# A change to a kernel

A Trainium2 kernel in raw Bass. Each change is traced through the code before it is run; then its result is given, and at the end why.

## The inputs

From the reference program:

~~~python
D_MODEL = 1024
BATCH = 1
SEQ = 256
DEPTH = 2
ROPE_THETA = 500000.0
NORM_EPS = 1e-6
QBLOCK = 128
N_BRANCH = 3
MLA_HEADS = 8
MLA_NOPE = 64
MLA_ROPE = 32
MLA_V = 64
MLA_Q_RANK = 384
MLA_KV_RANK = 256
HEAD_DIM = 64
PARTIAL_ROT_DIM = HEAD_DIM // 4
DIL_CONFIGS = ((128, 1), (512, 4), (2048, 16))
DIL_GROUPS = len(DIL_CONFIGS)
DIL_HEADS = 6
DIFF_HEADS = 4
D_FF = 2816
CONV_WIDTH = 3
GATE_COLS = N_BRANCH * D_MODEL
MLA_COLS = MLA_Q_RANK + MLA_KV_RANK + MLA_ROPE
DIL_COLS = DIL_GROUPS * 3 * DIL_HEADS * HEAD_DIM
DIFF_COLS = 3 * DIFF_HEADS * 2 * HEAD_DIM
IN_COLS = GATE_COLS + MLA_COLS + DIL_COLS + DIFF_COLS
SPLITS = [GATE_COLS, GATE_COLS + MLA_COLS, GATE_COLS + MLA_COLS + DIL_COLS]
MLA_OUT = MLA_HEADS * MLA_V
DIL_OUT = DIL_HEADS * HEAD_DIM
DIFF_OUT = DIFF_HEADS * 2 * HEAD_DIM
kernel_name = 'hybrid_mla_dilated_diff_encoder'
_drawn_inputs = setup_inputs
def setup_inputs(seed: int = 0) -> dict:
    key = jax.random.key(seed)
    ks = jax.random.split(key, 24)
    f32 = jnp.float32
    def nrm(k, shape, scale):
        return jax.random.normal(k, shape, f32) * scale
    def gain(k, n):
        return 1.0 + 0.02 * jax.random.normal(k, (DEPTH, n), f32)
    x = jax.random.normal(ks[0], (BATCH, SEQ, D_MODEL), f32)
    positions = jnp.arange(SEQ, dtype=jnp.int32)[None, :] + jax.random.randint(ks[1], (BATCH, 1), 0, 1024, dtype=jnp.int32)
    return {
        'x': x,
        'positions': positions,
        'attn_pre_norm': gain(ks[2], D_MODEL),
        'w_in': nrm(ks[3], (DEPTH, D_MODEL, IN_COLS), D_MODEL ** -0.5),
        'mla_q_norm': gain(ks[4], MLA_Q_RANK),
        'mla_w_uq': nrm(ks[5], (DEPTH, MLA_Q_RANK, MLA_HEADS * (MLA_NOPE + MLA_ROPE)), MLA_Q_RANK ** -0.5),
        'mla_kv_norm': gain(ks[6], MLA_KV_RANK),
        'mla_w_ukv': nrm(ks[7], (DEPTH, MLA_KV_RANK, MLA_HEADS * (MLA_NOPE + MLA_V)), MLA_KV_RANK ** -0.5),
        'diff_lambda': nrm(ks[8], (DEPTH, 4, HEAD_DIM), 0.1),
        'diff_subln': gain(ks[9], 2 * HEAD_DIM),
        'w_branch_mla': nrm(ks[10], (DEPTH, MLA_OUT, D_MODEL), MLA_OUT ** -0.5),
        'w_branch_dil': nrm(ks[11], (DEPTH, DIL_OUT, D_MODEL), DIL_OUT ** -0.5),
        'w_branch_diff': nrm(ks[12], (DEPTH, DIFF_OUT, D_MODEL), DIFF_OUT ** -0.5),
        'w_out': nrm(ks[13], (DEPTH, D_MODEL, D_MODEL), D_MODEL ** -0.5),
        'attn_post_norm': gain(ks[14], D_MODEL),
        'ffn_pre_norm': gain(ks[15], D_MODEL),
        'w_up': nrm(ks[16], (DEPTH, D_MODEL, 2 * D_FF), D_MODEL ** -0.5),
        'ffn_conv': nrm(ks[17], (DEPTH, CONV_WIDTH, 2 * D_FF), CONV_WIDTH ** -0.5),
        'w_down': nrm(ks[18], (DEPTH, D_FF, D_MODEL), D_FF ** -0.5),
        'ffn_post_norm': gain(ks[19], D_MODEL),
    }
def setup_inputs(seed=0):
    import zlib
    import numpy as np
    out = dict(_drawn_inputs(seed))
    spreads = {}
    factors = {'mla_q_norm': 8.0,
     'mla_kv_norm': 8.0,
     'ffn_post_norm': 3.623,
     'diff_lambda': 3.863,
     'diff_subln': 8.0}
    for name, (base, spread) in spreads.items():
        noise = np.random.default_rng([zlib.crc32(name.encode()), seed]).standard_normal(out[name].shape)
        drawn = base * np.exp(spread * noise) if base else spread * noise
        out[name] = __import__('jax').numpy.asarray(drawn.astype(out[name].dtype))
    for name, factor in factors.items():
        out[name] = (out[name] * factor).astype(out[name].dtype)
    return out
~~~

## The kernel

This version passes the check below. Parts that the changes do not touch are left out, as marked.

~~~python
from contextlib import ExitStack
import math
import numpy as np
import concourse.bass as bass
from concourse import mybir
F32 = mybir.dt.float32
F32R = mybir.dt.float32r
BF16 = mybir.dt.bfloat16
I32 = mybir.dt.int32
ALU = mybir.AluOpType
ACT = mybir.ActivationFunctionType
AX = mybir.AxisListType
P = 128
D = 1024
SEQ = 256
DEPTH = 2
NT = SEQ // P
# ... lines 18 to 30 left out
MLA_SCALE = float(QK_M) ** -0.5
SCALE = float(HD) ** -0.5
MASKED = -(2.0 ** 100)
NB = 4
X_START = 4
BASE = 1
# ... lines 37 to 43 stand in the diff
    for c in range(2):
        pieces += [("mla", c, k, 4, 336) for k in (0, 4)]
    pieces += [("diff", 0, k, 4, 512) for k in (0, 4)]
    pieces += [("diff", 1, 0, 4, 512), ("uq", 0, 0, 3, 384), ("diff", 1, 4, 4, 512), ("uq", 1, 0, 3, 384)]
    pieces += [("diff", 2, 0, 4, 512), ("ukv", 0, 0, 2, 512), ("diff", 2, 4, 4, 512), ("ukv", 1, 0, 2, 512)]
    for c in range(9):
# ... lines 50 to 57 left out
    for u in range(NU + 1):
        if u < NU:
            pieces += [("up", 2 * u, 0, 8, 256), ("up", 2 * u + 1, 0, 8, 256)]
        if u > 0:
            pieces += [("down", u - 1, 0, 2, 1024)]
    return pieces
PIECES = plan_pieces()
NPIECE = len(PIECES)
# ... lines 66 to 72 stand in the diff
    if kind in ("uq", "ukv") or (k0 + nk == 8 and ((kind == "diff" and c < 2) or (kind == "dil" and c % 3 < 2))):
        return 2
    return 0
PAIRS = 14
NPV = 11
LAST_PAIR = [0, 1, 2, 3, 4, 5, 6, 7, 9, 11, 13]
def plan_steps():
# ... lines 80 to 128 left out
    assert not waiting
# ... lines 130 to 134 left out
    while n < PIECES.index(("out", 0, 0, 4, 512)):
        w()
    s.append(("turn", "merged"))
# ... lines 138 to 140 left out
    while n < NPIECE:
# ... lines 142 to 149 left out
assert all(x[0] == "tq" for x in T_ORDER[:N_EARLY])
def plan_tiles():
    tiles, first = [], {}
    for n, (kind, c, k0, nk, cols) in enumerate(PIECES):
        if kind == "up" or (kind == "down" and c > 0):
# ... lines 155 to 158 left out
        halves = max(1, cols // 512) if cols == 1024 else 1
        order = [(h, t) for t in range(NT) for h in range(halves)] if kind == "down" else [(h, t) for h in range(halves) for t in range(NT)]
# ... lines 161 to 164 left out
assert NTILE % NB == 0
BY_DVE = ("bmla", "bdiff", "bdil", "out", "down")
GROUP_END = {}
for _n, _p in enumerate(PIECES):
    if _p[0] == "up" or (_p[0] == "down" and _p[1] < NU - 1):
        continue
    if _p[0] == "down" or _p[2] + _p[3] == K_TOTAL[_p[0]]:
        _m = max(m for m, x in enumerate(TILES) if x[0] == _p[0] and (_p[0] == "down" or x[1] == _p[1]))
        GROUP_END[_m] = _n
NFULL = NTILE - len(GROUP_END)
def completing_piece(m):
    kind, c = TILES[m][0:2]
    return max(n for n, x in enumerate(PIECES) if x[0] == kind and (kind == "down" or x[1] == c))
DONE_ORDER = sorted(range(NTILE), key=lambda m: (completing_piece(m), m))
def full_count(m):
    return sum(1 for x in DONE_ORDER[:DONE_ORDER.index(m) + 1] if x not in GROUP_END)
def emptied(n):
    who = "dve" if TILES[n][0] in BY_DVE else "act"
    if TILES[n][0] in ("out", "down"):
        while n + 1 < NTILE and TILES[n + 1][0] == TILES[n][0]:
            n += 1
    return who, sum(1 for m in DONE_ORDER[:DONE_ORDER.index(n) + 1] if (TILES[m][0] in BY_DVE) == (who == "dve"))
# ... lines 187 to 193 left out
TURN_BANKS = {"attn": [(0, 2), (2, 2), (4, 2), (6, 2)], "merged": [(0, 2), (2, 2), (4, 2), (6, 2)],
              "ffn": [(0, 2), (2, 2), (4, 2), (6, 2)], "latent": [(0, 2), (2, 2), (4, 1)]}
TURN_BEFORE = {"attn": 0, "latent": 4, "merged": 7, "ffn": 11}
# ... lines 197 to 210 left out
def build_trunk(nc, a, out):
    with ExitStack() as ctx:
        def sb(name, shape, dt=F32, scope=ctx):
            return scope.enter_context(nc.sbuf_tensor(name, shape, dt))
        def sem(name):
            return ctx.enter_context(nc.semaphore(name))
        sb("pad_512", [P, 96])
# ... lines 218 to 226 stand in the diff
        cosT = sb("cosT", [P, NT, 16])
        sinT = sb("sinT", [P, NT, 16])
        par_all = sb("par_all", [P, DEPTH, NPAR])
        small = sb("small", [P, 64])
        rope_a = sb("rope_a", [P, 256])
# ... lines 232 to 239 left out
        with ExitStack() as one:
# ... lines 241 to 255 left out
        with ExitStack() as two:
# ... lines 257 to 260 left out
            merged = sb("merged", [P, NT, D], scope=two)
# ... lines 262 to 264 left out
        with ExitStack() as three:
# ... lines 266 to 269 left out
        with ExitStack() as five:
# ... lines 271 to 280 left out
        with ExitStack() as four:
# ... lines 282 to 293 left out
        def probs_slot(g, part):
            return g % 4 if g < 8 else 2 * (g % 2) + part
        ss = small[:, 0:8]
        inverse_roots = small[:, 8:16]
        mean_eps = small[:, 32:40]
        negmax = small[:, 40:44]
        rowsum = small[:, 44:48]
        rinv = small[:, 48:52]
        rstd_attn = small[:, 52:54]
# ... lines 303 to 309 stand in the diff
        turn_full, turn_hi, turn_emptied = sem("turn_full"), sem("turn_hi"), sem("turn_emptied")
        t_full, t_emptied = sem("t_full"), sem("t_emptied")
        score_full, max_done, exp_done, probs_ready = sem("score_full"), sem("max_done"), sem("exp_done"), sem("probs_ready")
        o_full, o_hi, o_emptied = sem("o_full"), sem("o_hi"), sem("o_emptied")
        diff_rows, diff_hi, diff_lo = sem("diff_rows"), sem("diff_hi"), sem("diff_lo")
        squares, rstd_done = sem("squares"), sem("rstd_done")
        ffn_squares, xn_done = sem("ffn_squares"), sem("xn_done")
        lat_squares, lat_normed = sem("lat_squares"), sem("lat_normed")
        attn_means, latent_means, latent_roots = sem("attn_means"), sem("latent_means"), sem("latent_roots")
        head_means, head_roots = sem("head_means"), sem("head_roots")
        means_ready, roots_ready = sem("means_ready"), sem("roots_ready")
        merged_ready = sem("merged_ready")
        post_squares, x_ready = sem("post_squares"), sem("x_ready")
        conv_mid, conv_done = sem("conv_mid"), sem("conv_done")
        gelu_done, g_ready, g_hi_done, g_lo_done = sem("gelu_done"), sem("g_ready"), sem("g_hi_done"), sem("g_lo_done")
        gain_landed = sem("gain_landed")
        x_landed = sem("x_landed")
        positions_landed, parameters_landed, par_turned = sem("positions_landed"), sem("parameters_landed"), sem("par_turned")
        attn_gain_landed = sem("attn_gain_landed")
        lambda_landed = sem("lambda_landed")
        ident_ready, distance_ready, class_ready, masks_ready = sem("ident_ready"), sem("distance_ready"), sem("class_ready"), sem("masks_ready")
        angles, tables, lam_sums, lam_exps = sem("angles"), sem("tables"), sem("lam_sums"), sem("lam_exps")
        seeded = sem("seeded")
        par_ready, out_landed = sem("par_ready"), sem("out_landed")
        slot_claimed, key_claimed = sem("slot_claimed"), sem("key_claimed")
# ... lines 335 to 339 left out
        def weight_source(l, kind, c, k0, nk, cols):
            if kind in ("mla", "diff", "dil", "gate"):
                c0 = {"mla": MLA0 + 336 * c, "diff": DIFF0 + 512 * c, "dil": DIL0 + 384 * c, "gate": 512 * c}[kind]
                src = a["w_in"]
            elif kind == "uq":
                src, c0 = a["mla_w_uq"], 384 * c
            elif kind == "ukv":
                src, c0 = a["mla_w_ukv"], 512 * c
            elif kind in ("bmla", "bdil", "bdiff"):
                src, c0 = a["w_branch_" + kind[1:]], 0
            elif kind == "out":
                src, c0 = a["w_out"], 512 * c
            elif kind == "up":
                src, c0 = a["w_up"], (c % 2) * D_FF + 256 * (c // 2)
            else:
# ... lines 355 to 363 stand in the diff
            return cols.rearrange("p (r j) -> p r j", r=4)
        def own_order2(cols):
            return cols.rearrange("p (c j r) -> p c r j", c=2, r=4)
        def by_class2(cols):
            return cols.rearrange("p (c r j) -> p c r j", c=2, r=4)
        def class_rows(dram):
            view = dram[0].rearrange("(j r) d -> r j d", r=4)
# ... lines 371 to 377 stand in the diff
            for t in range(NT):
                for h in range(2):
                    s = slice(h * 512, h * 512 + 512)
                    part, t_of, dst = class_rows(out)[2 * t + r_odd]
                    eng.wait_ge(x_ready, X_START + 8 * DEPTH - 4 + 2 * t + h + 1)
                    eng.dma_start(dst[:, s], x[part, t_of, s]).then_inc(out_landed, 16)
        block = ctx.enter_context(nc.Block())
        @block.sync
        def _(sp):
            for t in range(NT):
                for h in range(2):
# ... lines 389 to 403 stand in the diff
        def _(pool):
            nc.gpsimd.memset(ident[:], 0.0)
            nc.gpsimd.memset(minus_half[:], -0.5)
            nc.gpsimd.memset(half[:], 0.5)
            pool.drain()
# ... lines 409 to 432 left out
            def rope(view, heads, first, half, t):
                step = 16 // half
                xr = view[:, :, first:first + 2 * half].rearrange("p h (s f) -> p h s f", s=2)
                shape = [P, heads, 2, half]
                c = cosT[:, t, ::step].rearrange("p (a b f) -> p a b f", a=1, b=1).broadcast_to(shape)
                s = sinT[:, t, ::step].rearrange("p (a b f) -> p a b f", a=1, b=1).broadcast_to(shape)
# ... lines 439 to 444 left out
                nc.gpsimd.tensor_tensor(xr[:, :, 0, :], ca[:, :, 0, :], sa[:, :, 1, :], ALU.subtract)
                return nc.gpsimd.tensor_tensor(xr[:, :, 1, :], ca[:, :, 1, :], sa[:, :, 0, :], ALU.add)
            for l in range(DEPTH):
# ... lines 448 to 459 left out
                for n in DONE_ORDER:
# ... lines 461 to 476 left out
                    elif kind == "ukv":
                        pool.sem_inc(key_claimed, 1)
# ... lines 479 to 490 left out
        def _(act):
            act.sem_inc(t_emptied, BASE)
# ... lines 493 to 498 left out
            def rope_tables():
                act.wait_ge(angles, 1)
                nc.scalar.activation(sinT[:], ang[:], ACT.Sin)
                nc.scalar.activation(cosT[:], turns[:], ACT.Sin).then_inc(tables, 1)
            def lambda_exps():
# ... lines 504 to 513 stand in the diff
                if n == 0:
                    act.wait_ge(rstd_done, l + 1)
                src = bank[n % NB]
                wait_tile(act, l, n)
                if n in STAGE_OF:
                    s = STAGE_OF[n]
# ... lines 520 to 522 left out
                    if kind == "uq":
                        last = nc.scalar.activation(dst[:, 0:384], src[:, 0:384], ACT.Copy)
                    elif kind == "dil":
                        last = nc.scalar.activation(dst[:, 0:384], src[:, 0:384], ACT.Copy, scale=rstd)
                    elif kind == "diff":
                        last = nc.scalar.activation(dst, src[:], ACT.Copy, scale=rstd)
                    else:
                        kv = src[:].rearrange("p (h w) -> p h w", h=4)
                        nc.scalar.activation(dst[:, 0:384].rearrange("p (h w) -> p h w", h=4)[:, :, 0:NOPE], kv[:, :, 0:NOPE], ACT.Copy)
                        last = nc.scalar.activation(v_mla[:, t, 4 * c:4 * c + 4, :], kv[:, :, NOPE:], ACT.Copy)
                elif kind == "mla":
                    last = nc.scalar.activation(mla_seq[:, t, 336 * c:336 * c + 336], src[:, 0:336], ACT.Copy, scale=rstd)
                elif kind == "diff":
                    last = nc.scalar.activation(v_diff[:, t, :], src[:], ACT.Copy, scale=rstd)
                elif kind == "dil":
                    last = nc.scalar.activation(v_dil[:, t, c // 3, :], src[:, 0:384], ACT.Copy, scale=rstd)
# ... lines 539 to 541 left out
            def empty_t(l, key):
# ... lines 543 to 546 left out
                if what == "tq":
                    kind, c, h, t = TILES[STAGED[i]]
                    rows = slice(t * P, (t + 1) * P)
                    if kind == "uq" or kind == "ukv":
                        dst = (mla_qT if kind == "uq" else mla_kT)[0:QK_M, 4 * c:4 * c + 4, rows]
                        nc.scalar.activation(dst, T_BANK[0:QK_M, :].rearrange("p (h q) -> p h q", h=4), ACT.Copy,
                                             scale=MLA_SCALE if kind == "uq" else 1.0).then_inc(t_emptied, 1)
                    elif kind == "diff":
                        dst = (diff_qT if c == 0 else diff_kT)[:, :, rows]
                        nc.scalar.activation(dst, T_BANK[:].rearrange("p (h q) -> p h q", h=4), ACT.Copy,
                                             scale=SCALE if c == 0 else 1.0).then_inc(t_emptied, 1)
                    else:
                        dst = (dil_qT if c % 3 == 0 else dil_kT)[:, :, c // 3, rows]
                        nc.scalar.activation(dst, T_BANK[:, 0:384].rearrange("p (h q) -> p h q", h=3), ACT.Copy,
                                             scale=SCALE if c % 3 == 0 else 1.0).then_inc(t_emptied, 1)
                elif what == "tp":
                    if i < 16:
                        g, qt, part = i // 2, i % 2, 0
                        freed = g - 4
                    else:
                        pair, qt, part = dil_place(i)
# ... lines 568 to 571 left out
                    slot = probs_slot(g, part)
                    if 8 <= i < 16:
                        nc.scalar.activation(probsT[:, slot, 0:2, :].rearrange("p k (t q) -> p t k q", t=2),
                                             T_BANK[:].rearrange("p (t k q) -> p t k q", t=2, k=2), ACT.Copy).then_inc(t_emptied, 1)
                    else:
                        nc.scalar.activation(probsT[:, slot, :, qt * P:qt * P + P], T_BANK[:].rearrange("p (b q) -> p b q", b=4),
                                             ACT.Copy).then_inc(t_emptied, 1)
                else:
                    nc.scalar.activation(diff_o[:, i, :], T_BANK[:], ACT.Copy, scale=par_all[:, l, G_SUB:G_SUB + 1]).then_inc(t_emptied, 1)
                    act.wait_ge(t_emptied, BASE + l * NTB + (n + 1))
                    nc.scalar.activation(diff_oT[:, 0, :, i * P:i * P + P], diff_o[:, i, :].rearrange("p (h q) -> p h q", h=4),
                                         ACT.Copy).then_inc(diff_hi, 1)
            def empty_turn(l, what):
# ... lines 585 to 588 left out
                for b, (k0, nk) in enumerate(TURN_BANKS[what]):
                    m = TURN_BEFORE[what] + b
                    if what == "attn" and l == 0 and b == 1:
                        split_hi(l, 0)
                    if what == "attn" and l == 0 and b == 3:
                        split_hi(l, 1)
                    act.wait_ge(turn_full, l * NTURN + (m + 1))
                    src = bank[4 + b]
                    if what == "merged":
                        last = nc.scalar.activation(hT_hi[:, k0:k0 + 2, :], src[:].rearrange("p (k q) -> p k q", k=2), ACT.Copy, scale=0.5)
                    else:
                        dst = latT_hi if what == "latent" else hT_hi
                        g0 = {"attn": PRE_A, "ffn": PRE_F, "latent": G_Q}[what]
                        for k in range(nk):
# ... lines 603 to 605 left out
                            last = nc.scalar.activation(col, from_bank, ACT.Copy,
# ... lines 607 to 624 left out
            def pre_scale(l, t):
                act.wait_ge(roots_ready, l * 6 + (ROOT["pre", t] + 1))
                for h in range(2):
                    s = slice(h * 512, h * 512 + 512)
                    nc.scalar.activation(xn[:, t, s], x[:, t, s], ACT.Copy, scale=roots[:, ROOT["pre", t]:ROOT["pre", t] + 1]).then_inc(xn_done, 1)
            for l in range(DEPTH):
                if l:
                    split_hi(l, 0)
                for step in STEPS:
                    what = step[0]
                    if what == "pre":
# ... lines 636 to 641 stand in the diff
                        act.dma_start(post_gain[:], a["attn_post_norm"][l, :].partition_broadcast(P)).then_inc(gain_landed, 16)
                        if l == 0:
                            lambda_exps()
                    elif what == "turn":
                        empty_turn(l, step[1])
                        if step[1] == "ffn":
                            split_hi(l, UP0 + 1)
                    elif what == "mid":
                        post_square(l, 0, 0, 1)
                        pre_square(l, 0)
                        post_square(l, 0, 1, 1)
                        pre_scale(l, 0)
                        pre_square(l, 1)
                        act.dma_start(post_gain[:], a["ffn_post_norm"][l, :].partition_broadcast(P)).then_inc(gain_landed, 16)
                        pre_scale(l, 1)
# ... lines 657 to 667 left out
                    elif what in ("tq", "tp", "td"):
                        empty_t(l, step)
                    elif what == "soft":
                        p = step[1]
# ... lines 672 to 687 left out
                    elif what == "pv":
                        g = step[1]
                        if g < 4 or g >= 8:
                            act.wait_ge(o_full, l * NPV + (g + 1))
                            if g < 4:
                                nc.scalar.activation(mla_oT[:, g, 0, :], O_BANK[:, 0:SEQ], ACT.Copy).then_inc(o_hi, 1)
                            else:
                                nc.scalar.activation(dil_oT[:, g - 8, 0, :], O_BANK[:, 0:SEQ], ACT.Copy).then_inc(o_hi, 1)
# ... lines 696 to 709 stand in the diff
                                ch = 22 * b + 2 * u + j
                                last = nc.scalar.activation(conv[:, u % 2, b, j * SEQ:(j + 1) * SEQ],
                                                            bank[4 + c % 4][:, j * SEQ:(j + 1) * SEQ], ACT.Copy,
                                                            scale=par_all[:, l, 44 + ch:45 + ch])
                            last.then_inc(conv_mid, 1)
                            if c % 2 == 1:
                                act.wait_ge(conv_done, BASE + l * 2 * NU + c)
# ... lines 717 to 723 stand in the diff
                            for m in range(f, f + tiles_of(n)):
                                empty_tile(l, m)
            store_rows(act, 1)
# ... lines 727 to 733 stand in the diff
            V.memset(table_seed[:], 0.0).then_inc(seeded, 1)
            inv = np.power(500000.0, -np.arange(0, ROPE, 2, dtype=np.float64) / ROPE).astype(np.float32)
            for k in range(16):
                V.memset(inv_freq[:, k:k + 1], float(inv[k]))
            dve.wait_ge(par_turned, 1)
            V.tensor_copy(par_all[:, :, PRE_A:PRE_A + 8], bank[0][:, 0:16].rearrange("p (l c) -> p l c", l=DEPTH)).then_inc(par_ready, 1)
            dve.drain()
            def rope_angles():
# ... lines 742 to 755 left out
                for part in pieces_2pi():
                    V.scalar_tensor_tensor(out=ang[:], in0=turns[:], scalar=-part, in1=ang[:], op0=ALU.mult, op1=ALU.add)
# ... lines 758 to 784 left out
                V.tensor_reduce(lam_sum[:], lam_prod[:], AX.X, ALU.add).then_inc(lam_sums, 1)
            def lambda_parameters():
                dve.wait_ge(lam_exps, 1)
                for l in range(DEPTH):
                    V.tensor_scalar(par_all[:, l, G_SUB:G_SUB + 1], par_all[:, l, G_SUB:G_SUB + 1], 1.0 - lambda_init(l), None, ALU.mult)
# ... lines 790 to 799 stand in the diff
                    if what == "attn" and l == 0 and b == 1:
                        split_lo(l, 0)
                    if what == "attn" and l == 0 and b == 3:
                        split_lo(l, 1)
                    dve.wait_ge(turn_hi, l * NTURN + (m + 1))
                    src = bank[4 + b]
                    if what == "merged":
                        last = V.scalar_tensor_tensor(out=hT_lo[:, k0:k0 + 2, :], in0=src[:].rearrange("p (k q) -> p k q", k=2), scalar=0.5,
                                                      in1=hT_hi[:, k0:k0 + 2, :].bitcast(F32), op0=ALU.mult, op1=ALU.subtract)
                    else:
                        hi, lo = (latT_hi, latT_lo) if what == "latent" else (hT_hi, hT_lo)
                        g0 = {"attn": PRE_A, "ffn": PRE_F, "latent": G_Q}[what]
                        for k in range(nk):
                            lo_k, hi_k, from_bank = lo[:, k0 + k, :], hi[:, k0 + k, :].bitcast(F32), src[:, k * SEQ:(k + 1) * SEQ]
                            if what == "ffn":
                                lo_k, hi_k, from_bank = own_order(lo_k), own_order(hi_k), by_class(from_bank)
                            last = V.scalar_tensor_tensor(out=lo_k, in0=from_bank, scalar=par_all[:, l, g0 + k0 + k:g0 + k0 + k + 1],
                                                          in1=hi_k, op0=ALU.mult, op1=ALU.subtract)
# ... lines 818 to 834 left out
            def normalise(l, i):
# ... lines 836 to 840 left out
                if i < 8:
                    for h in range(2):
                        s = slice(h * SEQ, (h + 1) * SEQ)
                        last = V.tensor_scalar(probs[:, b, s], probs[:, b, s], rinv[:, 2 * b + h:2 * b + h + 1], None, ALU.mult)
                elif i < 16 and b == 0:
                    for t in range(NT):
                        s = slice(t * SEQ, (t + 1) * SEQ)
                        last = V.tensor_scalar(probs[:, 0, s], probs[:, 0, s], rinv[:, t:t + 1], None, ALU.mult)
                elif i < 16:
                    V.tensor_scalar(rinv[:, 2:4], rinv[:, 2:4], par_all[:, l, LAM:LAM + 1], None, ALU.mult)
                    dve.drain()
                    for t in range(NT):
                        s = slice(t * SEQ, (t + 1) * SEQ)
# ... lines 854 to 858 left out
            def empty_o(l, g):
                if g < 4:
                    dve.wait_ge(o_hi, l * 7 + (g + 1))
                    V.tensor_tensor(mla_oT[:, g, 1, :], O_BANK[:, 0:SEQ], mla_oT[:, g, 0, :].bitcast(F32), ALU.subtract).then_inc(o_emptied, 1)
# ... lines 863 to 866 left out
                else:
                    pair = g - 8
                    dve.wait_ge(o_hi, l * 7 + (5 + pair))
                    V.tensor_tensor(dil_oT[:, pair, 1, :], O_BANK[:, 0:SEQ], dil_oT[:, pair, 0, :].bitcast(F32), ALU.subtract).then_inc(o_emptied, 1)
                if 4 <= g < 8:
                    h = g - 4
                    dve.drain()
                    cols = diff_o[:, :, h * P:(h + 1) * P]
                    squares_of = head_squares[:].rearrange("p (t d) -> p t d", t=NT)
                    V.tensor_tensor(squares_of, cols, cols, ALU.mult)
# ... lines 877 to 893 left out
            def post_gained(l, which, t, h):
                m = post_tile(which, t, h)
                s = slice(h * 512, h * 512 + 512)
                dve.wait_ge(post_squares, l * 8 + (which * 4 + (2 * t if which else t + h) + h + 1))
                V.tensor_tensor(post_scratch(which, t)[:, s], bank[m % NB][:], post_gain[:, s], ALU.mult).then_inc(tile_emptied_dve, 1)
            def post_scratch(which, t):
                return square_ffn[:] if which else merged[:, t, :]
            def post_add(l, which, t):
# ... lines 902 to 904 left out
                for h in range(2):
                    s = slice(h * 512, h * 512 + 512)
                    V.scalar_tensor_tensor(out=x[:, t, s], in0=post_scratch(which, t)[:, s], scalar=roots[:, j:j + 1], in1=x[:, t, s],
                                           op0=ALU.mult, op1=ALU.add).then_inc(x_ready, 1)
            def empty_branch(l, n):
                kind = PIECES[n][0]
                f = first_of(n)
                for m in range(f, f + 4):
                    h, t = TILES[m][2:4]
                    s = slice(h * 512, h * 512 + 512)
                    g0 = {"bmla": 0, "bdil": D, "bdiff": 2 * D}[kind] + h * 512
                    wait_tile(dve, l, m)
                    if kind == "bmla":
                        V.scalar_tensor_tensor(out=merged[:, t, s], in0=gates[:, t, g0:g0 + 512], scalar=1.0, in1=bank[m % NB][:],
                                               op0=ALU.add, op1=ALU.mult).then_inc(tile_emptied_dve, 1)
                    else:
# ... lines 921 to 924 left out
                        last = V.tensor_tensor(merged[:, t, s], merged[:, t, s], gs, ALU.add)
                        if kind == "bdil":
                            last.then_inc(merged_ready, 1)
            for l in range(DEPTH):
                if l:
                    split_lo(l, 0)
                for step in STEPS:
                    what = step[0]
                    if what == "pre":
# ... lines 934 to 939 stand in the diff
                    elif what == "params" and l == 0:
                        other_parameters()
                    elif what == "lambda" and l == 0:
                        lambda_sums()
                        lambda_parameters()
                    elif what == "turn":
                        empty_turn(l, step[1])
                        if step[1] == "ffn":
                            split_lo(l, UP0 + 1)
                        if step[1] == "merged":
                            split_lo(l, OUT0 + 1)
                    elif what == "mid":
                        for t in range(NT):
                            dve.wait_ge(post_squares, l * 8 + (t + 3))
                            mean((0, t), 4 + 2 * t)
                            post_gained(l, 0, t, 1)
                            post_add(l, 0, t)
                            dve.wait_ge(ffn_squares, l * NT + (t + 1))
                            mean(("pre", t), 2 * t)
# ... lines 959 to 978 left out
                    elif what == "soft":
                        negmax_of(l, step[1])
                    elif what == "norm":
                        normalise(l, 2 * step[1])
                        normalise(l, 2 * step[1] + 1)
                    elif what == "pv":
                        empty_o(l, step[1])
                    elif what == "heads":
                        normalise_heads(l)
                    elif what == "td":
                        t = step[1]
                        dve.wait_ge(diff_hi, l * 2 + (t + 1))
                        V.tensor_tensor(diff_oT[:, 1, :, t * P:t * P + P], diff_o[:, t, :].rearrange("p (h q) -> p h q", h=4),
                                        diff_oT[:, 0, :, t * P:t * P + P].bitcast(F32), ALU.subtract).then_inc(diff_lo, 1)
# ... lines 993 to 1000 stand in the diff
                            dve.wait_ge(gain_landed, (l * 2 + 1) * 16)
                            for t in range(NT):
                                post_gained(l, 0, t, 0)
                        elif kind == "up":
                            u, b = c // 2, c % 2
# ... lines 1006 to 1019 left out
                            if c % 2 == 1:
                                dve.drain()
                                dve.wait_ge(gelu_done, l * NU + (u + 1))
                                V.tensor_tensor(conv[:, u % 2, 1, :], conv[:, u % 2, 1, :], conv[:, u % 2, 0, :], ALU.mult).then_inc(g_ready, 1)
                                dve.wait_ge(g_hi_done, l * NU + (u + 1))
                                V.tensor_tensor(by_class2(g_lo[:, u % 2, :]), own_order2(conv[:, u % 2, 1, :]),
                                                by_class2(g_hi[:, u % 2, :].bitcast(F32)), ALU.subtract).then_inc(g_lo_done, 1)
# ... lines 1027 to 1033 stand in the diff
                    PE.transpose(into, ident[:], ident[:])
            keep_clock(WARM_UP, bank[7][:, 0:P])
            pe.wait_ge(attn_gain_landed, 16)
            for l in range(DEPTH):
                last = PE.transpose(bank[0][:, 8 * l:8 * l + 8], par_rows[0:8, 3 * DEPTH + l, :], ident[0:8, 0:8])
            last.then_inc(par_turned, 1)
# ... lines 1040 to 1052 left out
            def rows(hi, lo, k, t):
                return hi[:, k, t * P:(t + 1) * P], lo[:, k, t * P:(t + 1) * P]
# ... lines 1055 to 1067 left out
                u = c
                return g_hi[:, u % 2, k * SEQ + t * P:k * SEQ + t * P + P], g_lo[:, u % 2, k * SEQ + t * P:k * SEQ + t * P + P]
            def wait_turned(l, kind, c, k):
                what = {"mla": "attn", "uq": "latent", "ukv": "latent", "out": "merged", "up": "ffn"}.get(kind)
                if what is None or c != 0:
                    return
# ... lines 1074 to 1080 stand in the diff
                    pe.wait_ge(hi_done, 1)
                    for kk, t in left[0:4]:
                        wait_turned(0, "mla", 0, kk)
# ... lines 1084 to 1095 stand in the diff
                    if (kk, t) == (7, 0):
                        last.then_inc(tile_full, 1)
                last.then_inc(piece_used, 1)
            def use_piece(l, n):
                if l == 0 and n < 2:
                    use_first(n)
                    return
                kind, c, k0, nk, cols = PIECES[n]
# ... lines 1104 to 1111 stand in the diff
                        pe.wait_ge(conv_done, BASE + l * 2 * NU + (c - 3))
                    for j in range(2):
                        for k in range(8):
                            if j == 0:
                                wait_turned(l, kind, c, k)
                            last = passes(bank[4 + c % 4][:, j * SEQ:(j + 1) * SEQ],
                                          (hi[:, k, j * P:(j + 1) * P], lo[:, k, j * P:(j + 1) * P]),
                                          hT_hi[:, k, :], hT_lo[:, k, :], k == 0, k == 7)
                    last.then_inc(piece_used, 1)
                    return
                halves = 2 if cols == 1024 else 1
                width = cols // halves
                if kind == "down":
# ... lines 1125 to 1127 left out
                else:
                    f = first_of(n)
                    start, stop = PIECES[parts[0]][2] == 0, k0 + nk == K_TOTAL[kind]
# ... lines 1131 to 1134 left out
                for m in range(f, f + NT * halves):
                    h, t = TILES[m][2:4]
                    if start:
                        if m >= NB:
                            who, count = emptied(m - NB)
                            if who == "act":
                                pe.wait_ge(tile_emptied_act, l * N_ACT + count)
                            else:
                                pe.wait_ge(tile_emptied_dve, BASE + l * N_DVE + count)
# ... lines 1144 to 1150 stand in the diff
                            if m == f:
                                wait_turned(l, kind, c, kk)
                            last = passes(bank[m % NB][:, 0:width], lhs_of(kind, c, kk, t),
                                          hi[:, k, h * 512:h * 512 + width], lo[:, k, h * 512:h * 512 + width],
                                          start and k == 0 and part == parts[0], stop and k == p_nk - 1 and part == n)
                        if m == f + NT * halves - 1:
                            last.then_inc(piece_used, 1)
                    if stop and m not in GROUP_END:
                        last.then_inc(tile_full, 1)
            def turn(l, what):
# ... lines 1161 to 1168 left out
                if what == "merged":
# ... lines 1170 to 1172 left out
                if what == "merged" or (what == "attn" and l == 0):
# ... lines 1174 to 1176 left out
                for b, t in order:
                    k0, nk = banks[b]
# ... lines 1179 to 1181 left out
                    if b % 2 == 0:
# ... lines 1183 to 1187 left out
                        elif what == "merged":
                            pe.wait_ge(merged_ready, l * 4 + (2 * h + t + 1))
                    rows = {"latent": mla_seq, "merged": merged, "attn": x, "ffn": xn}[what]
                    for k in range(nk):
# ... lines 1192 to 1212 left out
            def scores(l, p):
# ... lines 1214 to 1219 left out
                if p < 4:
                    for qt in range(2):
                        q = slice(qt * P, qt * P + P)
# ... lines 1223 to 1226 left out
                elif p < 8:
                    head = p - 4
                    for t in range(NT):
                        for m in range(2):
                            r = slice(64 * m, 64 * m + 64)
# ... lines 1232 to 1235 left out
                else:
                    pair, qt = dil_place(2 * p)[0:2]
                    q = slice(qt * P, qt * P + P)
                    for g in range(DIL_G):
                        cols = slice(0, SEQ) if g == 0 else slice(P + g * P, 2 * P + g * P)
                        for h in range(2):
                            r = slice(64 * h, 64 * h + 64)
                            last = PE.matmul(S_BANK[h][:, cols], dil_qT[r, pair, g, q], dil_kT[r, pair, g, :] if g == 0 else dil_kT[r, pair, g, q],
# ... lines 1244 to 1246 left out
            def products(l, g):
# ... lines 1248 to 1265 left out
                else:
                    pair = g - 8
                    for kt in range(2):
                        for h in range(2):
                            vs = slice((2 * pair + h) * HD, (2 * pair + h) * HD + HD)
                            PE.matmul(O_BANK[64 * h:64 * h + 64, 0:SEQ], v_dil[:, kt, 0, vs], probsT[:, probs_slot(g, h), kt, :],
                                      start=kt == 0, stop=False, skip_group_check=True)
                    for dg in (1, 2):
                        for t in range(NT):
                            for h in range(2):
                                vs = slice((2 * pair + h) * HD, (2 * pair + h) * HD + HD)
# ... lines 1277 to 1280 left out
            for l in range(DEPTH):
                for step in STEPS:
                    what = step[0]
                    if what == "turn":
                        turn(l, step[1])
                    elif what == "params" and l == 0:
                        turn_parameters()
                    elif what == "w":
                        use_piece(l, step[1])
                    elif what == "score":
                        scores(l, step[1])
                    elif what == "pv":
                        products(l, step[1])
                    elif what == "tq":
                        s = step[1]
                        T_BANK = wait_t(l, step)
# ... lines 1297 to 1306 left out
                    elif what == "tp":
                        i = step[1]
                        T_BANK = wait_t(l, step)
# ... lines 1310 to 1313 left out
                    elif what == "td":
                        t = step[1]
                        T_BANK = wait_t(l, step)
# ... lines 1317 to 1323 left out
def first_of(n):
    kind, c = PIECES[n][0:2]
    while n not in FIRST_TILE or PIECES[n][0:2] != (kind, c):
        n -= 1
    return FIRST_TILE[n]
def tiles_of(n):
    return 4 if PIECES[n][4] == 1024 else 2
# ... lines 1331 to 1346 left out
~~~

## The check

Each version is built for the chip and then run in the instruction-level simulator with its race detector on. The run must end, and the outputs must be finite and agree with the reference within bounds. A version can fail by a data race, a semaphore race, a deadlock, NaN or inf, wrong values, a read of memory that it has not written, or a refusal by the build. The simulator fills memory that was never written with NaN and refuses most reads of bytes that still belong to an earlier tile. The race detector takes semaphore waits and drains, with what follows from them, as order. Queue order serves between TensorE's matmuls and transposes, except in the row-tile case below; on another engine it does not order a compute instruction's write after an earlier compute instruction's read, whatever the distance. It also counts as data races, when nothing orders them, two engines on one PSUM bank and 32-partition quadrant, reads included; two matmuls from different row tiles of one tiling mode into one bank and quadrant; and two Pool instructions in which different Q7 cores both read or both write the same 16 partitions, the cores being counted from each operand's start partition. A wait on an engine's compute instruction covers its earlier compute instructions. Most reads of SBUF or PSUM bytes last written under another tensor's name are refused, padding included.

## Change 1, to the kernel above

~~~diff
--- before.py
+++ after.py
@@ -37,7 +37,8 @@
 WAITS = {"attn": (4, 14, 22), "ffn": (12, 24, 6)}
 WARM_UP = 12
 WARM_UP_LOAD = 14
-RING = 3
+HI_RING = 4
+LOW_RING = 5
 NU = D_FF // 256
 def plan_pieces():
     pieces = []
@@ -66,7 +67,6 @@
 OUT0 = PIECES.index(("out", 0, 0, 4, 512))
 UP0 = PIECES.index(("up", 0, 0, 8, 256))
 JOINED = [PIECES.index(("bdil", 0, 0, 2, 1024)), PIECES.index(("out", 1, 0, 4, 512))]
-assert NPIECE % RING == 0
 K_TOTAL = {"mla": 8, "diff": 8, "uq": 3, "ukv": 2, "dil": 8, "gate": 8, "bmla": 4, "bdiff": 4, "bdil": 3, "out": 8}
 def staged_by(n):
     kind, c, k0, nk, _ = PIECES[n]
@@ -218,9 +218,10 @@
         x = sb("x_rows", [P, NT, D])
         hT_hi = sb("hT_hi", [P, KD, SEQ], F32R)
         hT_lo = sb("hT_lo", [P, KD, SEQ], F32R)
-        raw = sb("w_raw", [P, RING, 2048])
-        w_hi = sb("w_hi", [P, RING, 2048], F32R)
-        w_lo = sb("w_lo", [P, RING, 2048], F32R)
+        with ExitStack() as under:
+            raw = sb("w_raw", [P, LOW_RING, 2048], scope=under)
+        w_low = sb("w_low", [P, LOW_RING, 2048], F32R)
+        w_hi = sb("w_hi", [P, HI_RING, 2048], F32R)
         post_gain = sb("post_gain", [P, D])
         ident = sb("ident", [P, P])
         mask = sb("mask", [P, NT, 512], BF16)
@@ -303,7 +304,7 @@
         half_rstd = small[:, 54:56]
         distance = rope_a[:, 0:P].bitcast(I32)
         other_class = rope_b[:, 0:P]
-        raw_landed = [sem(f"raw_landed{i}") for i in range(RING)]
+        raw_landed = [sem(f"raw_landed{i}") for i in range(LOW_RING)]
         hi_done, lo_done, piece_used = sem("hi_done"), sem("lo_done"), sem("piece_used")
         tile_full, tile_emptied_act, tile_emptied_dve = sem("tile_full"), sem("tile_emptied_act"), sem("tile_emptied_dve")
         roped = sem("roped")
@@ -355,9 +356,12 @@
                 src, c0, k0 = a["w_down"], 0, 2 * c
             view = src.rearrange("l (k p) n -> l p k n", p=P)
             return view[l, :, k0:k0 + nk, c0:c0 + cols]
-        def cut(buf, n):
+        def flat(buf, l, n):
             nk, cols = PIECES[n][3:5]
-            return buf[:, n % RING, 0:nk * cols].rearrange("p (k n) -> p k n", k=nk)
+            ring = HI_RING if buf is w_hi else LOW_RING
+            return buf[:, (l * NPIECE + n) % ring, 0:nk * cols]
+        def cut(buf, l, n):
+            return flat(buf, l, n).rearrange("p (k n) -> p k n", k=PIECES[n][3])
         def own_order(cols):
             return cols.rearrange("p (j r) -> p r j", r=4)
         def by_class(cols):
@@ -371,7 +375,7 @@
             return [(slice(64 * (r % 2), 64 * (r % 2) + 64), r // 2, view[r]) for r in range(4)]
         def wait_tile(eng, l, m):
             if m in GROUP_END:
-                eng.wait_ge(piece_used, l * NPIECE + (RING + GROUP_END[m] + 1))
+                eng.wait_ge(piece_used, l * NPIECE + (HI_RING + GROUP_END[m] + 1))
             else:
                 eng.wait_ge(tile_full, l * NFULL + full_count(m))
         def store_rows(eng, r_odd):
@@ -389,15 +393,15 @@
                     sp.dma_start(x[64 * h:64 * h + 64, t, :], tokens[h, :, t, :]).then_inc(x_landed, 16)
             for l in range(DEPTH):
                 for n, piece in enumerate(PIECES):
-                    if l or n >= RING:
-                        sp.wait_ge(lo_done, l * NPIECE + (n + 1))
-                    if l == 0 and n == RING + 3:
+                    if l or n >= LOW_RING:
+                        sp.wait_ge(piece_used, l * NPIECE + (HI_RING + n + 1 - LOW_RING))
+                    if l == 0 and n == 6:
                         for gain in GAINS[1:]:
                             sp.dma_start(*gain_rows(*gain)).then_inc(parameters_landed, 16)
                         sp.dma_start(par_rows[:, 0:3 * DEPTH, :],
                                      a["ffn_conv"].rearrange("l t (c p) -> c (l t) p", p=P)).then_inc(parameters_landed, 16)
                     sp.sem_inc(slot_claimed, 1)
-                    sp.dma_start(cut(raw, n), weight_source(l, *piece)).then_inc(raw_landed[n % RING], 16)
+                    sp.dma_start(cut(raw, l, n), weight_source(l, *piece)).then_inc(raw_landed[(l * NPIECE + n) % LOW_RING], 16)
             store_rows(sp, 0)
             sp.wait_ge(out_landed, 16 * 4 * 2)
         @block.gpsimd
@@ -504,10 +508,10 @@
                 act.wait_ge(lam_sums, 1)
                 nc.scalar.activation(lam_exp[:], lam_sum[:], ACT.Exp).then_inc(lam_exps, 1)
             def split_hi(l, n):
-                nk, cols = PIECES[n][3:5]
-                act.wait_ge(raw_landed[n % RING], (l * (NPIECE // RING) + (n // RING + 1)) * 16)
+                g = l * NPIECE + n
+                act.wait_ge(raw_landed[g % LOW_RING], (g // LOW_RING + 1) * 16)
                 act.wait_ge(piece_used, l * NPIECE + (n + 1))
-                nc.scalar.activation(w_hi[:, n % RING, 0:nk * cols], raw[:, n % RING, 0:nk * cols], ACT.Copy).then_inc(hi_done, 1)
+                nc.scalar.activation(flat(w_hi, l, n), flat(raw, l, n), ACT.Copy).then_inc(hi_done, 1)
             def empty_tile(l, n):
                 kind, c, h, t = TILES[n]
                 rstd = rstd_attn[:, t:t + 1]
@@ -636,6 +640,7 @@
                         if l:
                             split_hi(l, 1)
                         pre_attn(l)
+                        split_hi(l, 2)
                     elif what == "tables" and l == 0:
                         rope_tables()
                     elif what == "lambda":
@@ -696,14 +701,14 @@
                     elif what == "w":
                         n = step[1]
                         kind, c, k0, nk, cols = PIECES[n]
-                        if n + 2 < NPIECE and n != UP0 - 1:
-                            split_hi(l, n + 2)
+                        if n + 3 < NPIECE and n != UP0 - 2:
+                            split_hi(l, n + 3)
                         if kind == "out" and c == 0 and k0 == 4:
                             for t in range(NT):
                                 post_square(l, 0, t, 0)
                         if kind == "up":
                             u, b = c // 2, c % 2
-                            act.wait_ge(piece_used, l * NPIECE + (RING + n + 1))
+                            act.wait_ge(piece_used, l * NPIECE + (HI_RING + n + 1))
                             if u >= 2:
                                 act.wait_ge(g_lo_done, l * NU + (u - 1))
                             for j in range(2):
@@ -717,7 +722,7 @@
                                 nc.scalar.activation(conv[:, u % 2, 0, :], conv[:, u % 2, 0, :], ACT.Gelu_apprx_tanh).then_inc(gelu_done, 1)
                                 act.wait_ge(g_ready, l * NU + (u + 1))
                                 if u >= 2:
-                                    act.wait_ge(piece_used, l * NPIECE + (RING + PIECES.index(("down", u - 2, 0, 2, 1024)) + 1))
+                                    act.wait_ge(piece_used, l * NPIECE + (HI_RING + PIECES.index(("down", u - 2, 0, 2, 1024)) + 1))
                                 nc.scalar.activation(by_class2(g_hi[:, u % 2, :]), own_order2(conv[:, u % 2, 1, :]), ACT.Copy).then_inc(g_hi_done, 1)
                         elif kind != "down" and k0 + nk == K_TOTAL[kind] and kind not in BY_DVE:
                             f = first_of(n)
@@ -727,7 +732,6 @@
         @block.vector
         def _(dve):
             V = nc.vector
-            V.sem_inc(lo_done, RING)
             for started in (tile_emptied_dve, conv_done, o_emptied):
                 V.sem_inc(started, BASE)
             V.sem_inc(x_ready, X_START)
@@ -790,10 +794,8 @@
                     V.tensor_scalar(par_all[:, l, LAM:LAM + 1], lam_exp[:, l, 1:2], lam_exp[:, l, 0:1], -lambda_init(l), ALU.subtract, ALU.add)
                 dve.drain()
             def split_lo(l, n):
-                nk, cols = PIECES[n][3:5]
-                s = slice(0, nk * cols)
                 dve.wait_ge(hi_done, l * NPIECE + (n + 1))
-                V.tensor_tensor(w_lo[:, n % RING, s], raw[:, n % RING, s], w_hi[:, n % RING, s].bitcast(F32), ALU.subtract).then_inc(lo_done, 1)
+                V.tensor_tensor(flat(w_low, l, n), flat(raw, l, n), flat(w_hi, l, n).bitcast(F32), ALU.subtract).then_inc(lo_done, 1)
             def empty_turn(l, what):
                 for b, (k0, nk) in enumerate(TURN_BANKS[what]):
                     m = TURN_BEFORE[what] + b
@@ -934,6 +936,7 @@
                         if l:
                             split_lo(l, 1)
                         pre_attn(l)
+                        split_lo(l, 2)
                     elif what == "angles" and l == 0:
                         other_classes()
                         rope_angles()
@@ -993,8 +996,8 @@
                     elif what == "w":
                         n = step[1]
                         kind, c, k0, nk, cols = PIECES[n]
-                        if n + 2 < NPIECE and n not in (OUT0 - 1, UP0 - 1):
-                            split_lo(l, n + 2)
+                        if n + 3 < NPIECE and n not in (OUT0 - 2, UP0 - 2):
+                            split_lo(l, n + 3)
                         if kind in ("bmla", "bdiff", "bdil") and k0 + nk == K_TOTAL[kind]:
                             empty_branch(l, n)
                         elif kind == "out" and c == 0 and k0 == 4:
@@ -1027,7 +1030,7 @@
         @block.tensor
         def _(pe):
             PE = nc.tensor
-            pe.sem_inc(piece_used, RING)
+            pe.sem_inc(piece_used, HI_RING)
             pe.wait_ge(ident_ready, 1)
             def keep_clock(steps, into):
                 for _ in range(steps):
@@ -1074,7 +1077,7 @@
                 kk = k + 3 if kind == "ukv" else k
                 pe.wait_ge(turn_emptied, l * NTURN + (TURN_BEFORE[what] + kk // 2 + 1))
             def use_first(n):
-                hi, lo = cut(w_hi, n), cut(w_lo, n)
+                hi, lo = cut(w_hi, 0, n), cut(w_low, 0, n)
                 k0, cols = PIECES[n][2], PIECES[n][4]
                 left = [(k0 + k, t) for k in range(4) for t in range(NT)]
                 if n == 0:
@@ -1084,12 +1087,12 @@
                         a_hi, a_lo = rows(hT_hi, hT_lo, kk, t)
                         PE.matmul(bank[t][:, 0:cols], a_lo, hi[:, kk, :], start=kk == 0, stop=False)
                         PE.matmul(bank[t][:, 0:cols], a_hi, hi[:, kk, :], start=False, stop=False)
-                    pe.wait_ge(lo_done, 1 + RING)
+                    pe.wait_ge(lo_done, 1)
                     for kk, t in left[0:4]:
                         PE.matmul(bank[t][:, 0:cols], hT_hi[:, kk, t * P:(t + 1) * P], lo[:, kk, :], start=False, stop=False)
                     left = left[4:]
                 else:
-                    pe.wait_ge(lo_done, n + 1 + RING)
+                    pe.wait_ge(lo_done, n + 1)
                 for kk, t in left:
                     wait_turned(0, "mla", 0, kk)
                     last = passes(bank[t][:, 0:cols], rows(hT_hi, hT_lo, kk, t), hi[:, kk - k0, :], lo[:, kk - k0, :], False, kk == 7)
@@ -1104,8 +1107,8 @@
                 if n in JOINED:
                     return
                 parts = [n - 1, n] if n - 1 in JOINED else [n]
-                hi, lo = cut(w_hi, n), cut(w_lo, n)
-                pe.wait_ge(lo_done, l * NPIECE + (n + 1 + RING))
+                hi, lo = cut(w_hi, l, n), cut(w_low, l, n)
+                pe.wait_ge(lo_done, l * NPIECE + (n + 1))
                 if kind == "up":
                     u, b = c // 2, c % 2
                     if c >= 4:
@@ -1144,7 +1147,7 @@
                         else:
                             pe.wait_ge(tile_emptied_dve, BASE + l * N_DVE + 0)
                     for part in parts:
-                        hi, lo = cut(w_hi, part), cut(w_lo, part)
+                        hi, lo = cut(w_hi, l, part), cut(w_low, l, part)
                         p_k0, p_nk = PIECES[part][2:4]
                         for k in range(p_nk):
                             kk = k if kind == "down" else p_k0 + k
~~~

### Trace

1. The diff, in order.
   - Constants: `RING = 3` becomes `HI_RING = 4` and `LOW_RING = 5`, and the assert on `NPIECE % RING` goes.
   - Buffers: `raw` takes 5 slots and closes its scope at once; `w_low` (5 slots) takes its place; `w_hi` has 4 slots.
   - `raw_landed` has 5 semaphores. `flat`/`cut` index by `l * NPIECE + n`.
   - `wait_tile`, the "up" wait and the g_hi wait use `HI_RING` on `piece_used`.
   - SP waits on `piece_used` instead of `lo_done`.
   - `split_hi`/`split_lo` get new indices. Both gain a call for piece 2 after `pre_attn`, and the look-ahead goes from `n + 2` to `n + 3`.
   - The skipped steps become `UP0 - 2` (ACT) and `OUT0 - 2`, `UP0 - 2` (DVE).
   - The DVE's start of `lo_done` at 3 is removed, PE starts `piece_used` at 4, and PE's `lo_done` waits lose `RING`.

2. Space. Before: 3 × 3 × 8192 = 73728 bytes per partition. After: `w_low` over `raw` 5 × 8192 = 40960, plus `w_hi` 32768, gives 73728. No growth.

3. Can `w_low` lie over `raw`? `split_lo` reads `flat(raw, l, n)` and writes `flat(w_low, l, n)`, the same slot and length. The overlap is exact, and a two-input VectorE operation has no 2-port perf mode per the Trainium skill's page on DVE perf modes, so a split into halves does not arise. DMA writes under the name `raw`, both splits read `raw`, and PE reads `w_low` with the length just written. Names agree as long as `split_lo(n)` precedes PE's use of n. That order is the thing to test.

4. Slot release. Let g be the global piece. DMA g waits `piece_used >= g`; started at 4, that means pieces 0..g-5 used. For l=1, n=0: `NPIECE + 4 + 1 - 5 = NPIECE`, so piece NPIECE-5 is used. `split_hi` waits g+1, so g-4 is used, which matches 4 slots. `raw_landed[g % 5]` reaches `(g // 5 + 1) * 16`; the next DMA on that semaphore comes after g is used. All of this holds if the `lo_done` count really means "pieces 0..n are split".

5. Is `lo_done` consistent? The start value is gone, and PE waits `l * NPIECE + (n + 1)`. SP no longer waits on it. The count equals "pieces 0..n" only if splits are issued in piece order; the same holds for `hi_done`, which `split_lo` awaits as `n + 1`.

6. The start of a layer. Pieces 0 and 1 are split in the attn turn for l=0; for l=1 at the layer's head and in "pre"; piece 2 now follows `pre_attn`. Is "pre" after the attn turn? The step list's head is left out. Splitting 0 before the steps and 1 inside "pre" fits a turn between them, but no printed line shows it. Then step w 0 splits 3, w 1 splits 4: in order.

7. A middle trip, w n. ACT: `split_hi(n + 3)` needs piece n-1 used. Previously `n + 2` with ring 3 also needed n-1. The dependence of ACT and DVE on PE is unchanged, joined pieces included: a joined piece gets its increment while PE handles its successor.

8. Around OUT0 on the DVE. Printed: `while n < PIECES.index(("out", 0, 0, 4, 512)): w()`, then `s.append(("turn", "merged"))`, so w OUT0-1 precedes the merged turn.
   - w OUT0-3: `split_lo(OUT0)`, count OUT0+1 (l=0).
   - w OUT0-2: skipped.
   - w OUT0-1: the condition `n not in (OUT0 - 2, UP0 - 2)` is true, so `split_lo(OUT0 + 2)` runs, count OUT0+2.
   - merged turn: `empty_turn`, then `split_lo(l, OUT0 + 1)`, count OUT0+3.
   The old code skipped w OUT0-1 itself, so OUT0+1 came before OUT0+2. The new code exchanges the two.

9. What does PE see? For piece OUT0+1 it waits `lo_done >= OUT0 + 2`, which the split of OUT0+2 already meets. PE then reads `cut(w_low, l, OUT0 + 1)`. Does another wait close it? `wait_turned` waits `turn_emptied` for the merged banks, whose emptying on the DVE precedes `split_lo(OUT0 + 1)`; it does not cover the later split. The `tile_emptied_dve` wait concerns branch tiles emptied before the turn and applies only at `start`. Nothing printed orders DVE's write of slot (OUT0+1) % 5 before PE's read. Lines 1131–1134 are left out and are not counted on. PE's work on OUT0 probably gives the split time to finish, but that is no order. If PE came first, it would meet bytes still named `raw`.

10. Does the early increment harm further? PE's `piece_used` for OUT0+1 then lets SP reload that slot, with the DVE's read of `raw` unordered. It is the same fault.

11. Around UP0. ACT skips w UP0-2, but w UP0-1 now runs `split_hi(UP0 + 2)`, and UP0+1 waits for the ffn turn. After w UP0-1, `hi_done` stands at (UP0+1) + 1 = UP0+2. The DVE at w UP0-1 runs `split_lo(UP0 + 2)`, which waits `hi_done >= UP0 + 3`. The missing increment is ACT's `split_hi(l, UP0 + 1)` after `empty_turn` of "ffn". Before that stands ACT's "mid": `pre_scale` waits `roots_ready`, whose means come from the DVE's "mid" (`mean(("pre", t), 2 * t)`), and the DVE is held. The ffn turn must follow the out pieces, since it transposes `xn` made from their result. So a cycle closes here: DVE on ACT, ACT on DVE. This is a hang, later in layer 0.

12. The remaining places: operands keep their dtypes and engines, `w_low` is F32R as `w_lo` was, and `n == 6` equals the old `RING + 3`. No waiters on `slot_claimed` are printed.

13. Weighing. The shifted skip conditions leave step n-1 splitting a piece ahead of the one held for the turn. First met is OUT0+1 in layer 0: PE's read of `w_low` and the DVE's write are unordered on any schedule, and a detector working from waits should report them. The hang at UP0-1 comes later in the same layer and would be the first report only if races are gathered after the run. The forecast is a data race, with deadlock as the close second.

Verdict before the run: it fails with a data race (chance of passing: 3 in 100).

### Result

The version failed with a data race.

~~~text
RaceCondition: Single-core race (core 0)
READ(w_low) without proper synchronization with prior op WRITE(w_low) which is DVE instruction #281, but this READ is only synchronized with DVE instructions through #279.
Prior Instruction I-3200 : DVE TensorTensor wait:S[hi_done]>=52 out=[dt.float32r@w_low_set+2048:[[10240, 128], [1, 2048]]] in=[dt.float32@w_raw_set+2048:[[10240, 128], [1, 2048]], dt.float32@w_hi_set+6144:[[8192, 128], [1, 2048]]] op=AluOpType.subtract  update:S[lo_done]++1
Current Instruction I-6144 :  PE Matmult out=[dt.float32@bank0_set:[[512, 128], [1, 512]]] in=[dt.float32r@w_low_set+2048:[[10240, 128], [1, 512]], dt.float32r@hT_hi_set+1024:[[2048, 128], [1, 128]]] start_tensor_calc=False stop_tensor_calc=False tile_size=(128, 128) tile_position=(0, 0) 
~~~

## Trying a fix

Steps 8 and 9 found it: write #281 (`hi_done` 52) splits OUT0+1, piece 51, into `w_low` slot 1 after PE's count was met early, leaving PE synchronized only through #279. Splits must keep piece order: skip n-1 and defer piece +2, also at UP0 (step 11).

~~~diff
--- before.py
+++ after.py
@@ -651,5 +651,5 @@
                         empty_turn(l, step[1])
                         if step[1] == "ffn":
-                            split_hi(l, UP0 + 1)
+                            split_hi(l, UP0 + 2)
                     elif what == "mid":
                         post_square(l, 0, 0, 1)
@@ -702,5 +702,5 @@
                         n = step[1]
                         kind, c, k0, nk, cols = PIECES[n]
-                        if n + 3 < NPIECE and n != UP0 - 2:
+                        if n + 3 < NPIECE and n != UP0 - 1:
                             split_hi(l, n + 3)
                         if kind == "out" and c == 0 and k0 == 4:
@@ -949,7 +949,7 @@
                         empty_turn(l, step[1])
                         if step[1] == "ffn":
-                            split_lo(l, UP0 + 1)
+                            split_lo(l, UP0 + 2)
                         if step[1] == "merged":
-                            split_lo(l, OUT0 + 1)
+                            split_lo(l, OUT0 + 2)
                     elif what == "mid":
                         for t in range(NT):
@@ -997,5 +997,5 @@
                         n = step[1]
                         kind, c, k0, nk, cols = PIECES[n]
-                        if n + 3 < NPIECE and n not in (OUT0 - 2, UP0 - 2):
+                        if n + 3 < NPIECE and n not in (OUT0 - 1, UP0 - 1):
                             split_lo(l, n + 3)
                         if kind in ("bmla", "bdiff", "bdil") and k0 + nk == K_TOTAL[kind]:
~~~

Step w OUT0-2 now splits OUT0+1, the merged turn OUT0+2 and w OUT0 OUT0+3, so each count again names its pieces; UP0 follows the same pattern on ACT and DVE. The earlier splits wait only for piece n-1, which PE finishes without them. No buffer grows. The remaining risk is layer 1, which the first run never reached. A pass is likely. Chance of passing: 87 in 100.

The patched version passed the check.

The pass confirms that the patched version runs to its end without a race or deadlock; it was not run on a chip. The patch cures the fault, since split order is restored, and adds no wait. It moves the splits of UP0+1 and, on the DVE, OUT0+1 back ahead of their turns and defers UP0+2 and, on the DVE, OUT0+2 to the turns instead. No run tested the UP0 hunks alone. "wait only for piece n-1" is false: `split_hi` also waits `raw_landed`, and `split_lo` waits `hi_done`.

## Why change 1 failed

The rule comes from the code: a count of n + 1 means pieces 0..n only if splits run in piece order. Before the change, skipping `OUT0 - 1` with look-ahead 2 kept that order.

A chip is exposed too: the Trainium skill's architecture page calls unsynced concurrent access a real hazard, and PE could multiply by raw bytes. That is not run.

The trace in hindsight. The forecast of a data race was right. Step 8 decided it, and step 9 followed the counts to PE's early read; both hold.

Step 6 rested on a left-out head of the step list; the patched version, which keeps those lines, settles it for the simulator. Step 3's overlay of `w_low` on `raw` likewise passes there.

Step 11's second fault, the DVE waiting for UP0+3 while ACT stands at UP0+2, was not seen in a run, since the race was reported first. The patched version lacks it: both engines skip `UP0 - 1` and split UP0+2 after the ffn turn.

To carry over. When a look-ahead changes and a cumulative semaphore counts pieces, list the pieces in issue order around every skipped step. A count of c, started at 0, covers the first c pieces issued. Where piece n is not among the first n + 1, restore the order, wait for a higher count, or give the piece a semaphore of its own.
